# A change to a kernel

A Trainium2 kernel in Tile. Each change is traced through the code before it is run; then its result is given, and at the end why.

## The inputs

From the reference program:

~~~python
D_MODEL = 1024
BATCH = 1
SEQ = 512
DEPTH = 2
CTX_LEN = 256
GRID_W = 64
N_MIXERS = 4
MLP_HIDDEN = 4 * D_MODEL
N_MOD = 6
NORM_EPS = 1e-6
NEG_INF = -1e30
ATTN_HEADS = 16
ATTN_KV_HEADS = 4
ATTN_GROUP = ATTN_HEADS // ATTN_KV_HEADS
HEAD_DIM = D_MODEL // ATTN_HEADS
WINDOW = 128
ATTN_BLOCK = 128
ROPE_BASE = 10000.0
ROPE_AXIS_DIM = HEAD_DIM // 2
ROPE_FREQS = ROPE_AXIS_DIM // 2
GLA_HEADS = 4
GLA_KEY_DIM = D_MODEL // 2
GLA_VAL_DIM = D_MODEL
GLA_DK = GLA_KEY_DIM // GLA_HEADS
GLA_DV = GLA_VAL_DIM // GLA_HEADS
GLA_GATE_RANK = 16
GLA_TAU = 16.0
SCAN_CHUNK = 64
RWKV_HEAD_SIZE = 64
RWKV_HEADS = D_MODEL // RWKV_HEAD_SIZE
RWKV_DECAY_RANK = 64
RWKV_AAA_RANK = 64
RWKV_GATE_RANK = 128
RWKV_LN_EPS = 64e-5
L2_EPS = 1e-12
HGRN_EXPAND = 128
HGRN_HEADS = D_MODEL // HGRN_EXPAND
HGRN_FORGET_DIM = HGRN_HEADS * HGRN_EXPAND
HGRN_IN_DIM = D_MODEL // HGRN_HEADS
N_ATTN_LAYERS = (DEPTH + 3) // N_MIXERS
N_GLA_LAYERS = (DEPTH + 2) // N_MIXERS
DEPTH_2 = 1
CHUNK = 64
def setup_inputs(seed=0):
    out = dict(first_inputs(seed))
    for name, value in second_inputs(seed + 1).items():
        if name != "x":
            out[name + "_2"] = value
    return out
def setup_inputs(seed=0):
    import zlib
    import numpy as np
    out = dict(_drawn_inputs(seed))
    spreads = {}
    factors = {'g_post_mix': 3.098,
     'g_pre_mlp': 3.933,
     'g_post_mlp': 3.417,
     'attn_sink': 8.0,
     'gla_g_norm': 5.267,
     'mix_norm_gain_2': 5.508,
     'b_gate_2': 8.0,
     'q_gain_2': 8.0,
     'k_gain_2': 8.0,
     'rel_bias_2': 7.785,
     'ssm_lambda_re_2': 188.592,
     'ssm_lambda_im_2': 10.226,
     'ssm_log_step_2': 3.302,
     'ssm_b_re_2': 23.326,
     'ssm_b_im_2': 21.641,
     'ssm_c_re_2': 23.464,
     'ssm_c_im_2': 23.508,
     'b_glu_2': 36.629,
     'group_bias_2': 64.0,
     'expert_bias_2': 64.0,
     'ffn_norm_gain_2': 8.0}
    for name, (base, spread) in spreads.items():
        noise = np.random.default_rng([zlib.crc32(name.encode()), seed]).standard_normal(out[name].shape)
        drawn = base * np.exp(spread * noise) if base else spread * noise
        out[name] = jnp.asarray(drawn.astype(out[name].dtype))
    for name, factor in factors.items():
        out[name] = (out[name] * factor).astype(out[name].dtype)
    return out
~~~

## The kernel

This version passes the check below. Parts that the changes do not touch are left out, as marked.

~~~python
import math
from contextlib import ExitStack
import numpy as np
import concourse.bass as bass
import concourse.tile as tile
from concourse import mybir
from concourse.masks import make_identity
F32 = mybir.dt.float32
F32R = mybir.dt.float32r
BF = mybir.dt.bfloat16
I32 = mybir.dt.int32
U32 = mybir.dt.uint32
AF = mybir.ActivationFunctionType
ALU = mybir.AluOpType
AX = mybir.AxisListType
SP = mybir.EngineType.SP
P = 128
D = 1024
KC = 8
L = 512
NCTX = 256
NEG = -1e30
EPS = 1e-6
def _unit_in(w, c=256):
    k, n = w.shape
    return np.ascontiguousarray(
        w.reshape(k // P, P, n // c, c).transpose(2, 1, 0, 3).reshape(n // c, P, -1))
def _unit_out(w):
    k, n = w.shape
    return np.ascontiguousarray(
        w.reshape(k // 256, 2, P, n).transpose(0, 2, 1, 3).reshape(k // 256, P, -1))
def _cols(v):
    return np.ascontiguousarray(v.reshape(-1, P).T)
# ... lines 34 to 47 left out
    def __init__(self):
        self.parts, self.at, self.n = [], {}, 0
    def add(self, name, a):
        a = np.ascontiguousarray(a, np.float32).reshape(P, -1)
        self.at[name] = (self.n, a.shape[1])
        self.parts.append(a)
        self.n += a.shape[1]
    def array(self):
        return np.concatenate(self.parts, axis=1)
# ... lines 57 to 125 left out
class Kern:
    def __init__(self, tc, A, at):
        self.tc, self.nc, self.A, self.at = tc, tc.nc, A, at
        self.stack = ExitStack()
        e = self.stack.enter_context
        self.c = e(tc.tile_pool(name="const", bufs=1))
        self.w = e(tc.tile_pool(name="wstream", bufs=2))
        self.s = None
        self.t = e(tc.tile_pool(name="tiny", bufs=6))
        self.dram = e(tc.tile_pool(name="dram", bufs=1, space=bass.MemoryType.DRAM))
        self.p2 = e(tc.tile_pool(name="ps2", bufs=2, space=bass.MemoryType.PSUM))
        self.p1 = e(tc.tile_pool(name="ps1", bufs=4, space=bass.MemoryType.PSUM))
        nc = self.nc
        self.small = self.c.tile([P, A["small"].shape[1]], F32, name="small")
        nc.sync.dma_start(self.small, A["small"])
        self.ident = self.c.tile([P, P], F32, name="ident")
        make_identity(nc, self.ident)
        self.identb = self.c.tile([P, P], BF, name="identb")
# ... lines 144 to 146 left out
        self.mhalf = self.c.tile([P, 4], F32, name="mhalf")
        nc.vector.memset(self.mhalf, -0.5)
    def right(self, name, bufs=1):
        return self.tc.tile_pool(name=name, bufs=bufs, side=self.sides["right"])
    def left(self, name, bufs=1):
        return self.tc.tile_pool(name=name, bufs=bufs, side=self.sides["left"])
    def opened(self, pool):
        st = ExitStack()
        return st.enter_context(pool), st
    def scratch(self, side="right"):
        st = ExitStack()
        self.s = st.enter_context(self.tc.tile_pool(name="scratch", bufs=1, side=side))
        return st
    def residual(self, ctx):
        lat = self.stack.enter_context(self.left("xl"))
        return [(lat if i < 4 else ctx).tile([P, D], F32, name=self.nm("x")) for i in range(6)]
    def sm(self, name):
        a, n = self.at[name]
        return self.small[:, a:a + n]
    def nm(self, s):
        self.n += 1
        return f"{s}_{self.n}"
    def raw(self, ap, tag="raw"):
        r = self.w.tile([P, 2048], F32, tag=tag, name=self.nm("raw"))
        self.nc.sync.dma_start(r, ap)
        return r
    def unit(self, ap, r=None):
        r = self.raw(ap) if r is None else r
        hi = self.w.tile([P, 2048], F32R, tag="whi", name=self.nm("whi"))
        lo = self.w.tile([P, 2048], F32R, tag="wlo", name=self.nm("wlo"))
        self.nc.scalar.copy(hi, r)
        self.nc.vector.tensor_sub(lo, r, hi.bitcast(F32))
        return hi, lo
    def bank(self):
        return self.p1.tile([P, 512], F32, tag="b", name=self.nm("b"))
    def bank2(self):
        return self.p2.tile([P, 1024], F32, tag="b2", name=self.nm("b2"))
    def tiny(self, n, dt=F32):
        return self.t.tile([P, n], dt, tag=f"t{n}", name=self.nm("t"))
    def mm3(self, out, ah, al, bh, bl, start, stop):
        mm = self.nc.tensor.matmul
        mm(out, ah, bh, start=start, stop=False)
        mm(out, ah, bl, start=False, stop=False)
        mm(out, al, bh, start=False, stop=stop)
    def mm3s(self, outs, ah, al, bhs, bls, start, stop):
        mm = self.nc.tensor.matmul
        for o, b in zip(outs, bhs):
            mm(o, ah, b, start=start, stop=False)
        for o, b in zip(outs, bls):
            mm(o, ah, b, start=False, stop=False)
        for o, b in zip(outs, bhs):
            mm(o, al, b, start=False, stop=stop)
# ... lines 199 to 207 left out
        for _ in range(3):
# ... lines 209 to 212 left out
    def sumsq(self, x, n=D):
        ss = self.tiny(1)
        junk = self.s.tile([P, D], BF, tag="junk", name=self.nm("junk"))
        self.nc.scalar.activation(junk[:, :n], x, AF.Square, accum_out=ss)
        return ss
    def prenorm(self, x, scale, shift, h, col, wide=True):
# ... lines 219 to 221 left out
        xn = self.s.tile([P, D], F32, tag="xn", name=self.nm("xn"))
        nc.vector.tensor_scalar(xn, x, r, None, op0=ALU.mult)
        f = self.s.tile([P, KC, P], F32, tag="h", name=self.nm("h"))
# ... lines 225 to 239 left out
    def postnorm(self, x, y, gate):
        nc = self.nc
        ss2 = self.tiny(2)
        for n, b in enumerate(y):
            junk = self.s.tile([P, D], BF, tag="junk", name=self.nm("junk"))
# ... lines 245 to 248 left out
        for n, b in enumerate(y):
            d = slice(n * 512, n * 512 + 512)
            t = self.s.tile([P, 512], F32, tag="pn", name=self.nm("pn"), bufs=2)
            nc.vector.scalar_tensor_tensor(t, b, r, gate[:, d], op0=ALU.mult, op1=ALU.mult)
            nc.vector.tensor_add(x[:, d], x[:, d], t)
    def mod_init(self):
        nc = self.nc
        self.csil = self.c.tile([P, KC, 32], F32, name="csil")
        nc.vector.memset(self.csil, 0.0)
        nc.scalar.activation(self.csil[:, :, 0:2], self.sm("c").rearrange("p (k b) -> p k b", b=2), AF.Silu)
        self.modT = [self.c.tile([P, 48, 2], F32, name=f"modT{l}") for l in range(2)]
        self.aff = {}
    def mod_half(self, pool, l, m, half, tag="rows", raws=("raw", "raw"), own=None):
        nc = self.nc
        b = self.bank()
        for u in range(2):
            w = self.A[f"w_mod{l}"][4 * m + 2 * half + u]
            if own:
                r = own.tile([P, 2048], F32, tag="mraw", name=self.nm("raw"), bufs=4)
# ... lines 268 to 276 left out
        rows = pool.tile([P, 4, P], F32, tag=tag, name=self.nm("rows"), bufs=1)
# ... lines 278 to 287 left out
    def mod_affine(self, l, which, ks=slice(0, KC)):
        nc = self.nc
        m0 = 0 if which == "mix" else 3
        if (l, which) not in self.aff:
            self.aff[l, which] = [self.c.tile([P, 2, KC], F32, name=self.nm("aff")) for _ in range(2)]
        sc, sh = self.aff[l, which]
        gp = self.sm(f"g_pre_{which}{l}")
        at = lambda m: slice(8 * m + ks.start, 8 * m + ks.stop)
# ... lines 296 to 300 left out
    def mod_gate(self, l, which, b, pool):
        nc = self.nc
        m = 2 if which == "mix" else 5
        v = self.tiny(KC)
        nc.vector.tensor_mul(v, self.modT[l][:, 8 * m:8 * m + 8, b], self.sm(f"g_post_{which}{l}"))
        out = pool.tile([P, D], F32, tag=f"gate{b}", name=self.nm("gate"))
        ps = self.bank2()
        for k in range(KC):
            nc.tensor.matmul(ps[:, k * P:k * P + P], v[:, k:k + 1].to_broadcast([P, P]), self.ident,
                             start=True, stop=True)
        nc.scalar.copy(out, ps)
        return out
    def inproj(self, hs, unit, m, outs, kcs=KC):
        wh, wl = unit
        n = wh.shape[1] // kcs
        for kc in range(kcs):
            c = slice(kc * n + m * P, kc * n + m * P + P)
            self.mm3s(outs, wh[:, c], wl[:, c], [h[0][:, kc, :] for h in hs], [h[1][:, kc, :] for h in hs],
                      kc == 0, kc == kcs - 1)
    def natproj(self, h, t, unit, out, kcs=KC):
        wh, wl = unit
        n = wh.shape[1] // kcs
        d = slice(t * P, t * P + P)
        for kc in range(kcs):
            c = slice(kc * n, kc * n + n)
            self.mm3(out, h[0][:, kc, d], h[1][:, kc, d], wh[:, c], wl[:, c], kc == 0, kc == kcs - 1)
    def pair(self, pool, tag, shape):
        return tuple(pool.tile(shape, F32R, tag=tag + x, name=self.nm(tag)) for x in "hl")
def first_norm(K, h):
    nc, A = K.nc, K.A
    hi, lo = h
    K.mod_init()
    with K.left("start") as sp, K.scratch():
        xT = sp.tile([P, KC, NCTX + L], F32, name="xT")
        xs = []
        for i in range(6):
            xs.append(sp.tile([P, D], F32, tag="xi", name=K.nm("x"), bufs=6))
            nc.sync.dma_start(xs[i], A["ctx"][i] if i < 2 else A["x"][i - 2])
        def turned(i, x):
            r = K.rsqrt(K.sumsq(x), 1, D)
            nc.vector.tensor_scalar(x, x, r, None, op0=ALU.mult)
            b = K.bank2().rearrange("p (k t) -> p k t", k=KC)
            for kc in range(KC):
                nc.tensor.transpose(b[:, kc, :], x[:, kc * P:(kc + 1) * P], K.ident)
            nc.scalar.copy(xT[:, :, i * P:i * P + P], b)
        def affine(kc):
            f = xT[:, kc, :]
            nc.vector.tensor_scalar(f[:, :NCTX], f[:, :NCTX], sc[:, 1, kc:kc + 1], sh[:, 1, kc:kc + 1],
                                    op0=ALU.mult, op1=ALU.add)
            nc.scalar.activation(f[:, NCTX:], f[:, NCTX:], AF.Identity, scale=sc[:, 0, kc:kc + 1],
                                 bias=sh[:, 0, kc:kc + 1])
            nc.scalar.copy(hi[:, kc, :], f)
            nc.vector.tensor_sub(lo[:, kc, :], f, hi[:, kc, :].bitcast(F32))
# ... lines 354 to 366 left out
def layer0_attn(K):
    tc, nc, A = K.tc, K.nc, K.A
    st = ExitStack()
    rp = st.enter_context(K.right("rope"))
    rope = rp.tile([P, 2, L], F32, name="rope")
# ... lines 372 to 377 left out
    with ExitStack() as left:
        qp = left.enter_context(tc.tile_pool(name="qkv", bufs=1))
        Q = [qp.tile([P, NCTX + L], F32R, name=K.nm("Q")) for _ in range(16)]
        KH = [qp.tile([P, NCTX + L], F32R, name=K.nm("KH")) for _ in range(4)]
        KL = [qp.tile([P, NCTX + L], F32R, name=K.nm("KL")) for _ in range(4)]
        V = qp.tile([P, 6, 256], F32, name="v")
        mask = qp.tile([P, 2, P], BF, name="mask")
# ... lines 385 to 389 left out
        sk = qp.tile([P, 3, 16], BF, name="sk")
        sr = qp.tile([P, 16], F32, name="sr")
        sink3 = qp.tile([3, 16], BF, name="sink3")
        one3 = qp.tile([3, P], BF, name="one3")
# ... lines 394 to 401 left out
        with st:
            swap = [(i + 16) % 32 for i in range(32)]
            def qk_chunk(u, m, isq):
                b = K.bank2()
                K.inproj([hc, hl], u, m, [b[:, 0:NCTX], b[:, 512:1024]])
                s = 0.125 if isq else 1.0
                r = rp.tile([P, NCTX + L], F32, tag="r", name=K.nm("r"), bufs=2)
                t = rp.tile([P, L], F32, tag="rt", name=K.nm("rt"), bufs=2)
                nc.scalar.activation(r[:, :NCTX], b[:, :NCTX], AF.Copy, scale=s)
                nc.vector.stream_shuffle(t, b[:, 512:], swap)
                nc.vector.tensor_mul(t, t, rope[:, 1, :])
                nc.vector.scalar_tensor_tensor(r[:, NCTX:], b[:, 512:], s, rope[:, 0, :], op0=ALU.mult, op1=ALU.mult)
                nc.vector.scalar_tensor_tensor(r[:, NCTX:], t, s, r[:, NCTX:], op0=ALU.mult, op1=ALU.add)
                return r
# ... lines 416 to 437 left out
        K.ctx_pool, K.ctx_close = K.opened(K.right("xc"))
        K.opool = ExitStack()
        op = K.opool.enter_context(K.right("oT"))
        oc = op.tile([P, KC, NCTX], F32, name="oTc")
        ol = op.tile([P, KC, L], F32, name="oTl")
        mods = [(0, m, x) for m in (2, 3, 4, 5) for x in range(2)]
        mods += [(1, m, x) for m in (1, 0) for x in range(2)]
        with K.right("att", 2) as ap:
            def scores(qb, j):
# ... lines 447 to 455 left out
                if lat and j % 2 == 0:
                    three = K.w.tile([P, 2048], F32, tag="wlo", name=K.nm("p3"))[:, :1926]
                    three = three.rearrange("p (g n) -> p g n", g=3)
                for g in range(4):
                    h = 4 * j + g
                    S = K.bank2()
# ... lines 462 to 475 left out
                    elif lat or g % 2 == 0:
                        p = ap.tile([P, 642], F32, tag="p", name=K.nm("p"), bufs=10)
# ... lines 478 to 483 left out
                    yield
                done.append((qb, j, pr, den, [2 + w for w in range(w0, w1 + 1)] + [0, 1]))
            def values(*two):
                qb, j, _, _, tiles = two[0]
                nt = len(tiles)
                for _, _, _, den, _ in two:
                    nc.vector.reciprocal(den, den)
                O = K.bank()
                for c, kt in enumerate(tiles):
                    if c % 2 == 0:
                        n_t[0] += n_t[0] > 0
                        if n_t[0] % 3:
                            w = K.w.tile([P, 2048], F32, tag="whi", name=K.nm("pt"))
                        else:
                            w = ap.tile([P, 2048], F32, tag="pt", name=K.nm("pt"), bufs=1)
                    ts = []
                    for i, (_, _, pr, _, _) in enumerate(two):
                        T = K.bank()
                        for g in range(4):
                            nc.tensor.transpose(T[:, g * P:g * P + P], pr[g][:, c * P:c * P + P], K.ident)
                        x = (c % 2 * 2 + i) * 512
                        ts.append(w[:, x:x + 512])
                        if i:
                            nc.vector.tensor_copy(ts[i], T)
# ... lines 508 to 518 left out
                R = K.bank()
# ... lines 520 to 548 left out
def out_full(K, w_units, tiles, finish, side="right", pre=(), cut=KC - 1, loaded=None):
    nc = K.nc
    with K.tc.tile_pool(name="wres", bufs=1, side=K.sides[side]) as wp:
        def split(i, o, t):
            oh = wp.tile([P, KC, P], F32R, tag="oh", name=K.nm("oh"), bufs=2)
            ol = wp.tile([P, KC, P], F32R, tag="ol", name=K.nm("ol"), bufs=2)
            for kcs, x in o if isinstance(o, list) else [(slice(0, KC), o)]:
                nc.scalar.copy(oh[:, kcs], x[:, :, t * P:t * P + P])
                nc.vector.tensor_sub(ol[:, kcs], x[:, :, t * P:t * P + P], oh[:, kcs].bitcast(F32))
            return oh, ol
        us = [pre[u] if pre else K.unit(w_units[u]) for u in range(2)]
        now = split(*tiles[0])
        for u in range(2, 4):
            r = K.raw(w_units[u])
            hi, lo = (wp.tile([P, 2048], F32R, name=K.nm("wr")) for _ in range(2))
            nc.scalar.copy(hi, r)
            nc.vector.tensor_sub(lo, r, hi.bitcast(F32))
            us.append((hi, lo))
        us = [[x.rearrange("p (a b) -> p a b", a=2) for x in u] for u in us]
        if loaded:
            loaded()
        last = None
        for x, (i, _, _) in enumerate(tiles):
            oh, ol = now
            bs = [K.bank(), K.bank()]
            for kc in range(KC):
                wh, wl = us[kc // 2]
                n = [slice(0, 512), slice(512, 1024)]
                K.mm3s(bs, oh[:, kc, :], ol[:, kc, :], [wh[:, kc % 2, x] for x in n],
                       [wl[:, kc % 2, x] for x in n], kc == 0, kc == KC - 1)
                if kc == 0 and x + 1 < len(tiles):
                    now = split(*tiles[x + 1])
                if last and kc == cut:
# ... lines 582 to 584 left out
def mlp(K, l, hs, nts, finish, swap, side, split=False, filler=None):
    tc, nc, A = K.tc, K.nc, K.A
    NB = 16
    ntile = sum(nts)
    where = [(g, t) for g, n in enumerate(nts) for t in range(n)]
    with tc.tile_pool(name="mlp", bufs=1, side=side) as mp, tc.tile_pool(name="mlph", bufs=4, side=side) as hp:
        acc = [mp.tile([P, D], F32, name=K.nm("acc")) for _ in range(ntile)]
        hid = {}
        def first(b):
            u = K.unit(A[f"w_mlp_in{l}"][b])
            hid[b] = []
            for m in range(2):
# ... lines 597 to 604 left out
                for g, c, n, out in parts:
                    hh, hl = (x[:, c:c + n] for x in pairs[g])
                    f = hp.tile([P, nts[g] * P], F32, tag=f"hf{g}", name=K.nm("hf"), bufs=1)[:, :n]
# ... lines 608 to 610 left out
                    nc.vector.tensor_sub(hl, f, hh.bitcast(F32))
                hid[b].append(pairs)
        def second(blocks):
            us = [K.unit(A[f"w_mlp_out{l}"][b]) for b in blocks]
            ks = [(b, m) for b in blocks for m in range(2)]
            for i, (g, t) in enumerate(where):
                d = slice(t * P, t * P + P)
                bs = [K.bank(), K.bank()]
                for x, (b, m) in enumerate(ks):
# ... lines 620 to 622 left out
                    K.mm3s(bs, hh[:, d], hl[:, d], [wh[:, x] for x in n], [wl[:, x] for x in n],
                           x == 0, x == len(ks) - 1)
                for n in range(2):
                    a = acc[i][:, n * 512:n * 512 + 512]
                    if blocks[0] == 0:
                        nc.scalar.copy(a, bs[n])
                    else:
                        nc.vector.tensor_add(a, a, bs[n])
                if blocks[-1] == NB - 1 and i:
                    finish(i - 1, [acc[i - 1][:, :512], acc[i - 1][:, 512:]])
            if blocks[-1] == NB - 1:
                finish(i, [acc[i][:, :512], acc[i][:, 512:]])
        for b in range(NB):
            first(b)
            if 0 < b < NB - 1:
                second([b - 1])
            if filler and b == 1:
                z = hp.tile([P, nts[0] * P], F32, tag="hf0", name=K.nm("hf"), bufs=1)
# ... lines 641 to 644 left out
        swap()
        second([NB - 2, NB - 1])
def layer0(K):
    A = K.A
    oc, ol, w_o = layer0_attn(K)
    X = K.residual(K.ctx_pool)
# ... lines 651 to 655 left out
    pre = lambda i, sc, sh, wide=True: K.prenorm(X[i], sc[:, i // 4], sh[:, i // 4], h[i // 4], i % 4 * P, wide)
    with K.scratch(), K.right("gate") as gp:
        gates = []
        def finish(i, bs):
            if not gates:
                gates.extend(K.mod_gate(0, "mix", b, gp) for b in range(2))
            K.postnorm(X[i], bs, gates[i // 4])
            if i < 4:
                pre(i, sc, sh)
        def loads():
            for i, x in enumerate(X):
                K.nc.sync.dma_start(x, A["x"][i] if i < 4 else A["ctx"][i - 4])
        out_full(K, A["w_o0"], [(i, ol, i) for i in range(4)] + [(4 + i, oc, i) for i in range(2)], finish,
                 pre=w_o, loaded=loads)
    K.opool.close()
    h[1] = K.pair(h_close.enter_context(K.left("h1c")), "hc", [P, KC, NCTX])
    with K.scratch(), K.right("gate") as gp:
        for i in (4, 5):
            pre(i, sc, sh, False)
        gates2 = []
        def swap():
            gates2.extend(K.mod_gate(0, "mlp", b, gp) for b in range(2))
            h_close.close()
            hp, K.h_close = K.opened(K.left("h2l"))
            hcp, K.hc_close = K.opened(K.left("h2c"))
            h[:] = [K.pair(hp, "hl", [P, KC, L]), K.pair(hcp, "hc", [P, KC, NCTX])]
        def finish2(i, y):
            K.postnorm(X[i], y, gates2[i // 4])
            pre(i, sc1, sh1)
        mlp(K, 0, list(h), [4, 2], finish2, swap, "right")
    K.ctx_close.close()
    return X[:4], h
def layer1_mix(K, hl, hc):
    tc, nc, A = K.tc, K.nc, K.A
    v, a, mm = nc.vector, nc.scalar, nc.tensor.matmul
    s = 1.0 / 16.0
    K.opool = ExitStack()
    qk = K.opool.enter_context(K.right("glaqk"))
    zq = qk.tile([P, 4, L], F32, name="zq")
    zk = qk.tile([P, 4, NCTX + L], F32, name="zk")
    st = ExitStack()
    zp = st.enter_context(K.right("gla"))
    zv = zp.tile([P, 6, D], F32, name="zv")
    zd = zp.tile([P, NCTX + L], F32R, name="zd")
    wu = zp.tile([P, 2, 512], F32R, name="wu")
    def v_unit(c):
        u = K.unit(A["gla_in"][4 + c])
        d = slice(c * 256, c * 256 + 256)
        for t in (2, 3, 4, 5, 0, 1):
            b = K.bank()
            K.natproj(hc if t < 2 else hl, t if t < 2 else t - 2, u, b[:, :256])
            a.copy(zv[:, t, d], b[:, :256])
    with K.right("glaw") as wp:
        v_unit(0)
        v_unit(1)
        wf = wp.tile([P, 2, 512], F32, name="wu_f")
        wh = wp.tile([P, 2, 512], F32R, name="wu_h")
        nc.scalar.dma_start(wf, A["gla_up"])
        less = wp.tile([P, 1], F32, name="less")
# ... lines 715 to 723 left out
        wd = [wp.tile([P, KC, 96], t, name=K.nm("wd")) for t in (F32, F32R, F32R)]
# ... lines 725 to 750 left out
    K.hc_close.close()
    pp = st.enter_context(K.right("glap", 2))
    og = pp.tile([P, 4, D], F32, name="og", bufs=1)
    gn = pp.tile([P, 256], F32, name="gla_gn", bufs=1)
    nc.scalar.dma_start(gn, A["gla_gn"][None, :].to_broadcast([P, 256]))
    ones = pp.tile([P, NCTX], F32, name="ones", bufs=1)
    v.memset(ones, 1.0)
    reset = pp.tile([P, L], F32, name="reset", bufs=1)
# ... lines 759 to 761 left out
    def gate_unit(c, u):
        d = slice(c * 256, c * 256 + 256)
        for t in range(4):
            b = K.bank()
            K.natproj(hl, t, u, b[:, :256])
            v.tensor_copy(og[:, t, d], b[:, :256])
    def decays(h):
        out = []
        for d in range(2):
# ... lines 771 to 775 left out
            e = pp.tile([P, NCTX + L], F32, tag="e", name=K.nm("e"), bufs=1)
            g = e
            cu = pp.tile([P, NCTX + L], F32, tag="cu", name=K.nm("cu"), bufs=1)
# ... lines 779 to 784 left out
            m3 = pp.tile([P, 3, 4], F32, tag=f"m3{d}", name=K.nm("m3"), bufs=4)
# ... lines 786 to 798 left out
            q = pp.tile([P, L], F32, tag=f"q{d}", name=K.nm("qd"), bufs=4 - 3 * d)
            k = pp.tile([P, NCTX + L], F32, tag=f"k{d}", name=K.nm("ki"), bufs=4 - 3 * d)
# ... lines 801 to 806 left out
            v.tensor_mul(ko, k, zk[:, h, :])
            out.append((qo, ko, m3))
        return out
    def states(h, dec):
# ... lines 811 to 815 left out
        kc_ = hp.tile([P, 4, P], F32, tag="ktc", name=K.nm("ktc"), bufs=1)
        a.copy(kc_, chunks(b))
        kt = []
        for d in range(2):
            lo, e_lm = (0, 2) if d == 0 else (1, 0)
            ke = hp.tile([P, 3, P], F32, tag=f"ke{d}", name=K.nm("ke"), bufs=1)
# ... lines 822 to 826 left out
            x = hp.tile([P, 3, P], F32, tag=f"kt{d}", name=K.nm("ktl"), bufs=1)
            a.copy(x, chunks(b)[:, :3])
            kt.append((lo, x))
        AT = hp.tile([P, 4, P], F32, tag="AT", name=K.nm("AT"))
        Af, Ab = K.bank(), K.bank()
# ... lines 832 to 843 left out
        S = hp.tile([P, 2, 256], F32, tag="S0", name=K.nm("S"))
        a.copy(S, b.rearrange("p (d x) -> p d x", d=2))
        S = [S[:, 0], S[:, 1]]
        ST = [[None] * 4, [None] * 4]
        for n in range(4):
            if n < 3:
                b = K.bank()
            for d in range(2):
                c = n if d == 0 else 3 - n
                ST[d][c] = S[d]
                if n < 3:
                    mm(half(b, d), kt[d][1][:, c - kt[d][0]], zv[:, 2 + c, vs], start=True, stop=True)
                    S2 = hp.tile([P, 256], F32, tag=f"S{d}{n}", name=K.nm("S"))
# ... lines 857 to 859 left out
        for d in range(2):
            x = chunks(dec[d][0])
            v.tensor_mul(x, x, dec[d][2][:, 2 * d, :, None].to_broadcast([P, 4, P]))
            qs.append(x)
        return AT, ST, qs
    def output(h, AT, ST, qs):
        O = K.bank2()
        ss = K.tiny(4)
        vs = slice(h * 256, h * 256 + 256)
        for c in range(4):
# ... lines 870 to 873 left out
            junk = hp.tile([P, 256], BF, tag="jk", name=K.nm("jk"))
# ... lines 875 to 877 left out
        for c in range(4):
            y = hp.tile([P, 256], F32, tag="y", name=K.nm("y"), bufs=4)
            v.scalar_tensor_tensor(y, O[:, c * 256:c * 256 + 256], r[:, c:c + 1], og[:, c, vs],
                                   op0=ALU.mult, op1=ALU.mult)
            ys.append(y)
        return h, ys
    def turn(h, ys):
        for t, dst in ((0, zq[:, h, :]), (1, zk[:, h, NCTX:])):
            b = K.bank()
            for c in range(4):
                nc.tensor.transpose(b[:, c * P:c * P + P], ys[c][:, t * P:t * P + P], K.ident)
            a.copy(dst, b)
# ... lines 890 to 906 left out
    K.h_close.close()
    hp = st.enter_context(K.right("glah", 2))
    dbl = hp.tile([P, P], F32, name="dbl", bufs=1)
    v.tensor_scalar(dbl, K.ident, 1.0, None, op0=ALU.add)
    upper = hp.tile([P, P], F32, name="upper", bufs=1)
# ... lines 912 to 914 left out
    upi = hp.tile([P, P], I32, name="upi", bufs=1)
    v.tensor_copy(upi, upper)
    S, Y = {}, {}
    for h in range(6):
# ... lines 919 to 927 left out
        for i in range((2, 2, 1, 1, 1, 1)[h]):
            K.mod_half(hp, *mods.pop(0), tag="ktc", raws=(("whi", "wlo"), ("raw", "raw"))[i])
        if 1 <= h < 5:
            Y[h - 1] = output(h - 1, *S[h - 1])
# ... lines 932 to 937 left out
def layer1(K, X, h, ssm):
# ... lines 939 to 941 left out
    h3 = K.pair(hp, "hl", [P, KC, L])
    with K.scratch(), K.right("gate") as gp:
        gates = []
        def finish(i, bs):
            if not gates:
                gates.append(K.mod_gate(1, "mix", 0, gp))
            K.postnorm(X[i], bs, gates[0])
            K.prenorm(X[i], sc[:, 0], sh[:, 0], h3, i * P)
        out_full(K, K.A["w_o1"], [(i, oT, i) for i in range(4)], finish)
    K.opool.close()
    h = []
    with K.scratch(), K.right("gate") as gp:
        gates2 = []
        def swap():
            gates2.append(K.mod_gate(1, "mlp", 0, gp))
            t_close.close()
            h_close.close()
            hp, K.h_close = K.opened(K.left("h4"))
            h.extend(K.pair(hp, "hl", [P, KC, L]))
        def finish2(i, y):
            K.postnorm(X[i], y, gates2[0])
            K.prenorm(X[i], K.sm("mix_gain"), None, h, i * P)
        tp, t_close = K.opened(K.left("ssmt"))
        mlp(K, 1, [h3], [4], finish2, swap, "right", True, ssm.constants(tp))
    return h
class SSM:
    def __init__(self, K):
        self.K = K
        self.w1 = K.dram.tile([P, 2, 16, P], F32, name="ssm_w1")
        self.g = K.dram.tile([P, 2, 16, P], F32, name="ssm_g")
        self.k = K.dram.tile([16, 32, 15, 16], F32, name="ssm_k")
        self.a8 = K.c.tile([P, 2, 2, 16], F32, name="ssm_a8")
    def constants(self, tp):
        K = self.K
        nc, v, a = K.nc, K.nc.vector, K.nc.scalar
        tn = lambda *s: tp.tile([P] + list(s), F32, name=K.nm("st"), bufs=1)
# ... lines 978 to 982 left out
        B = tp.tile([P, 2, 16, 16], F32, name="ssm_b", bufs=1)
        C = tp.tile([P, 2, 16, 16], F32, name="ssm_c", bufs=1)
# ... lines 985 to 987 left out
        ki = tp.tile([P, 16], I32, name="ssm_ki", bufs=1)
        PR, PI = tn(9, 16), tn(9, 16)
# ... lines 990 to 997 left out
        def wrap(z):
            for cmp, s in ((ALU.is_gt, 1.0), (ALU.is_lt, -1.0)):
                v.tensor_scalar(t, z, s * math.pi, -s * 2 * math.pi, op0=cmp, op1=ALU.mult)
                add(z, z, t)
            v.tensor_scalar(z, z, 3.1415925, -3.1415925, op0=ALU.min, op1=ALU.max)
# ... lines 1003 to 1050 left out
        QR, QI = tn(8, 16), tn(8, 16)
# ... lines 1052 to 1058 left out
        W = w[:, :, 0:8]
        for part in range(2):
            F = tp.tile([P, 16, 8, 16], F32, tag="ssm_F", name=K.nm("F"), bufs=1)
# ... lines 1062 to 1066 left out
            for q in range(4):
# ... lines 1068 to 1070 left out
                f = tp.tile([P, 4, P], F32, tag="ssm_w", name=K.nm("w1"), bufs=2)
# ... lines 1072 to 1075 left out
        G = tn(2, 16, 9, 16)
# ... lines 1077 to 1090 left out
        bd = tp.tile([P, 2, 16, 32], F32, tag="ssm_F", name="ssm_bd", bufs=1)
# ... lines 1092 to 1102 left out
        kk = tp.tile([P, 4, P], F32, tag="ssm_w", name="ssm_kk", bufs=2)
        a.copy(kk, b.rearrange("p (q x) -> p q x", q=4))
        same = tn(16)
# ... lines 1106 to 1116 left out
    def inputs(self, zp, sp, u_rows):
        K = self.K
        nc, v, a = K.nc, K.nc.vector, K.nc.scalar
        ur = u_rows.rearrange("(j t) f -> j t f", t=8)
        UT = self.UT = zp.tile([P, 32, 64], F32, name="ssm_ut")
        Z = self.Z = zp.tile([P, 65, 2, 16], F32, name="ssm_z")
        v.memset(Z[:, 0], 0.0)
        for q in range(4):
            U = sp.tile([64, 8, P], F32, tag="ssm_u", name=K.nm("U"), bufs=1)
            nc.gpsimd.dma_start(U, ur[:, :, q * P:q * P + P])
            Ug = sp.tile([64, 8, 8, 16], F32, tag="ssm_ug", name=K.nm("Ug"), bufs=1)
# ... lines 1128 to 1132 left out
        for q in range(2):
            for part in range(2):
                w = sp.tile([P, 8, P], F32, tag="ssm_w1", name=K.nm("w1"), bufs=2)
# ... lines 1136 to 1142 left out
    def states(self, zp):
        v, Z = self.K.nc.vector, self.Z
        for j in range(1, 63):
            w = zp.tile([P, 2, 2, 16], F32, tag="ssm_t", name=self.K.nm("t"), bufs=2)
            v.tensor_mul(w, Z[:, j, :, None, :].to_broadcast([P, 2, 2, 16]), self.a8)
            v.tensor_add(Z[:, j + 1], Z[:, j + 1], w[:, 0])
            v.tensor_add(Z[:, j + 1], Z[:, j + 1], w[:, 1])
    def load(self, sp):
        nc = self.K.nc
        self.G = sp.tile([P, 2, 16, 2, P], F32, name="ssm_g2", bufs=1)
        self.W3 = sp.tile([P, 32, P], F32, name="ssm_w3", bufs=1)
        for part in range(2):
            for g in range(2):
                s = slice(64 * g, 64 * g + 64)
                nc.gpsimd.memset(self.G[s, part, :, 1 - g], 0.0)
                nc.sync.dma_start(self.G[s, part, :, g], self.g[s, part])
        for t in range(8):
            nc.sync.dma_start(self.W3[16 * t:16 * t + 16].rearrange("p g (t c) -> p g t c", t=8),
                              self.k[:, :, 7 - t:15 - t, :])
    def outputs(self, sp, Q, zT):
        K, Z, UT, G, W3 = self.K, self.Z, self.UT, self.G, self.W3
# ... lines 1164 to 1175 left out
        Y = sp.tile([P, 8, P], F32, tag="ssm_y", name=K.nm("Y"))
# ... lines 1177 to 1183 left out
def block2_mix(K, X, hl, ssm, out):
    tc, nc, A = K.tc, K.nc, K.A
    v = nc.vector
    u_d = K.dram.tile([512, 512], F32, name="u_rows")
    W = A["w_in2"]
    g_d = K.dram.tile([16, P, L], F32, name="gates_d")
    lo_, hi_ = slice(0, 64), slice(64, 128)
    with ExitStack() as left:
        yp = left.enter_context(K.left("b2y"))
        ya = K.pair(yp, "ya", [P, 4, L])
        zT = yp.tile([P, 4, L], F32, name="zT")
        sz, sz_close = K.opened(K.left("b2s"))
        zp, z_close = K.opened(K.left("b2"))
        qT = zp.tile([P, 4, L], F32, name="qT2")
        kT = zp.tile([P, 4, L], F32, name="kT2")
        V = zp.tile([P, 4, 512], F32, name="v2")
        with K.right("b2t", 2) as pp, K.right("b2i") as ip:
            qg = pp.tile([P, 64], F32, name="qg", bufs=1)
            v.tensor_scalar(qg, K.sm("q_gain"), 0.125, None, op0=ALU.mult)
            def u_unit(c):
                w = K.unit(W[c])
                for t in range(4):
                    b = K.bank()
                    K.natproj(hl, t, w, b[:, :256])
                    u = pp.tile([P, 256], F32, tag="u", name=K.nm("u"))
                    nc.scalar.copy(u, b[:, :256])
                    nc.gpsimd.dma_start(u_d[t * P:t * P + P, (c - 6) * 256:(c - 5) * 256], u)
            def qk_unit(c):
                w = K.unit(W[c])
                raw = pp.tile([P, 4, 4, 64], F32, tag="qr", name=K.nm("qr"))
                ss = K.tiny(16)
                for t in range(4):
# ... lines 1216 to 1219 left out
                    sq = pp.tile([P, 4, 64], F32, tag="sq", name=K.nm("sq"))
# ... lines 1221 to 1223 left out
            def qk_norm(c, raw, ss):
                r = K.rsqrt(ss, 16, 64)
                r3 = raw.rearrange("p t h d -> p (t h) d")
                v.tensor_mul(r3, r3, r[:, :, None].to_broadcast([P, 16, 64]))
                gn = qg if c < 2 else K.sm("k_gain")
                v.tensor_mul(r3, r3, gn[:, None, :].to_broadcast([P, 16, 64]))
                b = K.bank2().rearrange("p (m t) -> p m t", m=2)
                for m in range(2):
                    for t in range(4):
                        nc.tensor.transpose(b[:, m, t * P:t * P + P],
                                            raw[:, t, 2 * m:2 * m + 2].rearrange("p h d -> p (h d)"), K.ident)
                nc.scalar.copy((qT if c < 2 else kT)[:, 2 * (c % 2):2 * (c % 2) + 2, :], b)
            def v_unit(c):
                w = K.unit(W[c])
                d = slice((c - 4) * 256, (c - 3) * 256)
                for t in range(4):
                    b = K.bank()
                    K.natproj(hl, t, w, b[:, :256])
                    nc.scalar.copy(V[:, t, d], b[:, :256])
# ... lines 1243 to 1258 left out
        def gate_unit(c):
            w = K.unit(W[8 + c])
            for m in range(2):
                b = K.bank()
                K.inproj([hl], w, m, [b])
                gt = gpool.tile([P, L], F32, tag="g", name=K.nm("g"))
                nc.scalar.copy(gt, b)
                nc.gpsimd.dma_start(g_d[2 * c + m], gt)
                yield
        with K.right("at2", 2) as ap:
            def scores(h):
                TB = ap.tile([P, 512], F32, tag="tb", name=K.nm("tb"))
                nc.sync.dma_start(TB, A["rel"][h])
                nc.gpsimd.memset(TB[0:64, 448:512], NEG)
                s, o = (lo_, hi_) if h % 2 == 0 else (hi_, lo_)
                Q, KH, KL = (ap.tile([P, L], F32R, tag=x, name=K.nm(x), bufs=1) for x in ("Q2", "KH2", "KL2"))
# ... lines 1275 to 1282 left out
                for qt in range(4):
# ... lines 1284 to 1286 left out
                    S = Sb[:, qt % 2 * 512:qt % 2 * 512 + 512]
# ... lines 1288 to 1290 left out
                    sc = ap.tile([P, L], F32, tag="s", name=K.nm("s"))
# ... lines 1292 to 1295 left out
                    p = ap.tile([P, n], F32, tag=f"p{qt}", name=K.nm("p"), bufs=3)
                    nc.scalar.activation(p, sc[:, :n], AF.Exp, bias=nm, accum_out=den[:, qt:qt + 1])
                    pr.append(p)
                    yield
                done.append((h, pr, den))
            def values(*two):
                for h, pr, den in two:
# ... lines 1303 to 1305 left out
                O = K.bank()
                for kt in range(4):
                    d = slice(kt * P, 512)
                    pt = ap.tile([P, 2, 512], F32, tag="pt", name=K.nm("pt"))
                    for i, (h, pr, _) in enumerate(two):
                        T = K.bank()
# ... lines 1312 to 1325 left out
            def gates(c0, c1):
                for c in range(c0, c1):
                    yield from gate_unit(c)
# ... lines 1329 to 1346 left out
        K.opool = ExitStack()
        op = K.opool.enter_context(K.right("mT"))
        mT = op.tile([P, KC, L], F32, name="mT")
        gs = left.enter_context(K.right("gload", 4))
        def branch(w, y, m, f, row):
            b = K.bank()
            K.inproj([y], w, m, [b], kcs=4)
            g = gs.tile([P, L], F32, tag="g", name=K.nm("g"))
            nc.sync.dma_start(g, g_d[row])
            nc.scalar.activation(g, g, AF.Sigmoid, bias=bg[:, row:row + 1])
            return b, g
# ... lines 1358 to 1366 left out
        sz_close.close()
        ys = K.pair(left.enter_context(K.left("b2o")), "ys", [P, 4, L])
        with K.left("ssmz", 2) as sp:
            z = K.pair(sp, "z", [P, 4, L])
# ... lines 1371 to 1373 left out
            for f in range(4):
                b = K.bank()
                K.inproj([z], wg, f, [b], kcs=4)
                g = sp.tile([P, L], F32, tag="gl", name=K.nm("gl"))
# ... lines 1378 to 1389 left out
    def fin(i, bs):
        for n in range(2):
            d = slice(n * 512, n * 512 + 512)
            v.tensor_add(X[i][:, d], X[i][:, d], bs[n])
        if i == 0:
            for n in range(moe.NA):
                moe.fetch(n // 3, n % 3)
        moe.row(X[i], i)
# ... lines 1398 to 1400 left out
class Moe:
    CAP = 128
    EXTRA, MOST = 3, 7
    def __init__(self, K, out):
        self.K, self.out = K, out
        nc, v, gp = K.nc, K.nc.vector, K.nc.gpsimd
        CAP, MOST = self.CAP, self.MOST
        self.st = ExitStack()
        self.mp = self.st.enter_context(K.left("moe"))
        self.wp = self.st.enter_context(K.left("moew"))
        self.xp = self.st.enter_context(K.left("moex", 2))
        self.h_d = K.dram.tile([L, D], F32, name="h_rows")
        self.more = None
        one = self.one
        self.slots = one("slots", [P, P], BF)
        gp.iota(self.slots, pattern=[[1, P]], base=0, channel_multiplier=0, allow_small_or_imprecise_dtypes=True)
# ... lines 1417 to 1427 left out
        self.before = one("before", [P, P], BF)
        gp.memset(self.before, 1.0)
        gp.affine_select(self.before, self.before, pattern=[[1, P]], compare_op=ALU.is_gt, fill=0.0, base=0,
                         channel_multiplier=-1)
# ... lines 1432 to 1441 left out
        self.raws = {}
        self.n = self.nhi = 0
    NA, NB = 5, 5
    def one(self, name, shape, dt=F32):
        return self.mp.tile(shape, dt, name=name)
    def fetch(self, e, u, src=None, after=None):
        i = self.n % (self.NA + self.NB + 2)
        pool, bufs = (self.wp, self.NA) if i < self.NA else (self.K.w, 2) if i < self.NA + 2 else (self.more, self.NB)
        r = pool.tile([P, 2048], F32, tag="raw", name=self.K.nm("raw"), bufs=bufs)
        if after is not None:
            self.K.nc.vector.tensor_copy(r[:, 0:1], after)
        self.K.nc.sync.dma_start(r, self.K.A["w_e"][e, u] if src is None else src)
        self.raws[e, u] = r
        self.n += 1
    def row(self, x, t):
        K = self.K
        nc, v = K.nc, K.nc.vector
        d = slice(t * P, t * P + P)
        xT = self.xp.tile([P, KC, P], F32R, tag="xl", name=K.nm("xT")).bitcast(F32)
        b = K.bank2().rearrange("p (k t) -> p k t", k=KC)
        for k in range(KC):
            nc.tensor.transpose(b[:, k, :], x[:, k * P:k * P + P], K.ident)
        nc.scalar.copy(xT, b)
        ss = K.tiny(1)
        junk = self.xp.tile([P, D], BF, tag="junk", name=K.nm("junk"), bufs=1)
        nc.scalar.activation(junk, x, AF.Square, accum_out=ss)
        r = K.rsqrt(ss, 1, D)
        b = K.bank()
        for k in range(KC):
            nc.tensor.matmul(b[:, :20], xT[:, k, :], self.wr[:, k, :], start=k == 0, stop=k == KC - 1)
        v.scalar_tensor_tensor(self.lg[:, t, :], b[:, :20], r, K.sm("r_bias"), op0=ALU.mult, op1=ALU.add)
        h = self.xp.tile([P, KC, P], F32R, tag="xh", name=K.nm("h")).bitcast(F32).rearrange("p k t -> p (k t)")
        v.scalar_tensor_tensor(h, x, r, self.gain, op0=ALU.mult, op1=ALU.mult)
        nc.gpsimd.dma_start(self.h_d[d, :], h)
        nc.gpsimd.dma_start(self.out[d, :], x)
        self.last_h = h
    def route(self):
        K, one = self.K, self.one
        nc, v, a = K.nc, K.nc.vector, K.nc.scalar
        CAP, MOST = self.CAP, self.MOST
# ... lines 1482 to 1484 left out
        def softmax_num(x, e):
            v.tensor_reduce(m4, x, axis=AX.X, op=ALU.max)
            v.tensor_sub(e, x, bc(m4))
            a.activation(e, e, AF.Exp)
        def first_max(x, oh):
            v.tensor_reduce(m4, x, axis=AX.X, op=ALU.max)
            v.tensor_tensor(oh, x, bc(m4), op=ALU.is_equal)
            v.tensor_mul(oh, oh, self.pref[:, None, :].to_broadcast([P, 4, 4]))
            v.tensor_reduce(s4, oh, axis=AX.X, op=ALU.max)
            v.tensor_tensor(oh, oh, bc(s4), op=ALU.is_equal)
# ... lines 1495 to 1512 left out
        E = E4.rearrange("p x t e -> p (x t) e")
# ... lines 1514 to 1532 left out
        def placed(name, at, which, n, values):
# ... lines 1534 to 1537 left out
            for i, (parts, out, add) in enumerate(values):
                m = one(f"{name}{i}", [P, len(parts), 8, n], BF)
                for j, q in enumerate(parts):
                    v.tensor_mul(m[:, j], which, q[:, :, None].to_broadcast([P, 8, n]))
                d = o[:, i * n:i * n + n]
                for k in range(8):
                    for j in range(len(parts)):
                        nc.tensor.matmul(d, oh[:, k, :], m[:, j, k, :], start=k + j == 0, stop=k + j == 6 + len(parts))
                v.tensor_scalar(out, d, add, None, op0=ALU.add)
                yield
        N = 16 + MOST
        self.tab, self.wts = one("tab", [P, N], I32), one("wts", [P, N])
        w3 = one("w3", [P, 3, 8], BF)
        ids = [self.ids[:, j] for j in range(2)], self.tab, float(L)
        ws = [w3[:, j] for j in range(3)], self.wts, 0.0
        main = placed("oh", rank, E, 16, [(p, o[:, :16], a) for p, o, a in (ids, ws)])
# ... lines 1554 to 1599 left out
        yield from placed("ohx", q, which, MOST, [(p, o[:, 16:], a) for p, o, a in (ids, ws)])
    def gather(self, s, xe):
        at = bass.IndirectOffsetOnAxis(ap=self.tab[:, s:s + 1], axis=0)
        self.K.nc.gpsimd.indirect_dma_start(out=xe, out_offset=None, in_=self.h_d, in_offset=at, bounds_check=L - 1,
                                            oob_is_err=False)
        return xe, at
    def rows_in(self, pool, xe):
        K = self.K
        nc = K.nc
        x = K.pair(self.xp, "x", [P, KC, P])
        b = K.bank2().rearrange("p (k t) -> p k t", k=KC)
        for k in range(KC):
            nc.tensor.transpose(b[:, k, :], xe[:, k * P:k * P + P], K.ident)
        nc.scalar.copy(x[0], b)
        nc.vector.tensor_sub(x[1], b, x[0].bitcast(F32))
        return x
    def split(self, r):
        K = self.K
        pool = self.more if self.nhi % 3 == 2 else K.w
        self.nhi += 1
        hi, lo = (pool.tile([P, 2048], F32R, tag=t, name=K.nm(t)) for t in ("whi", "wlo"))
        K.nc.scalar.copy(hi, r)
        K.nc.vector.tensor_sub(lo, r, hi.bitcast(F32))
        return hi, lo
    def hidden(self, pool, x, unit, w, between=None):
        K = self.K
        b = K.bank()
        for k in range(KC):
            if k % 4 == 0:
                wh, wl = unit(k // 4)
            if k == 4 and between:
                between()
            c = slice((k % 4) * 512, (k % 4) * 512 + 512)
            K.mm3(b, x[0][:, k, :], x[1][:, k, :], wh[:, c], wl[:, c], k == 0, k == KC - 1)
        g = pool.tile([P, 256], F32, tag="g", name=K.nm("g"))
        K.nc.scalar.activation(g, b[:, :256], AF.Silu)
        K.nc.vector.scalar_tensor_tensor(g, g, w, b[:, 256:], op0=ALU.mult, op1=ALU.mult)
        return g
    def turn(self, pool, g):
        K = self.K
        b = K.bank()
        for k in range(2):
            K.nc.tensor.transpose(b[:, k * P:k * P + P], g[:, k * P:k * P + P], K.ident)
        gg = K.pair(pool, "g", [P, 2, P])
        bv = b[:, :256].rearrange("p (k t) -> p k t", k=2)
        K.nc.scalar.copy(gg[0], bv)
        K.nc.vector.tensor_sub(gg[1], bv, gg[0].bitcast(F32))
        return gg
    def down(self, g, unit, y, at):
        K = self.K
        b = K.bank2()
        bs = [b[:, :512], b[:, 512:]]
        wh, wl = unit(2)
        for k in range(2):
            n = [slice(k * D, k * D + 512), slice(k * D + 512, k * D + D)]
            K.mm3s(bs, g[0][:, k, :], g[1][:, k, :], [wh[:, x] for x in n], [wl[:, x] for x in n], k == 0, k == 1)
        K.nc.scalar.copy(y, b)
        K.nc.gpsimd.indirect_dma_start(out=self.out, out_offset=at, in_=y, in_offset=None, compute_op=ALU.add,
                                       bounds_check=L - 1, oob_is_err=False)
    def finish(self, X):
        K = self.K
        nc, tc, A = K.nc, K.tc, K.A
        EXTRA, MOST = self.EXTRA, self.MOST
        N = 16 + EXTRA
        mo = ExitStack()
        self.more = mo.enter_context(K.right("moer"))
        pool = mo.enter_context(K.right("moep", 2))
        XE = X[:2] + [self.xp.tile([P, KC, P], F32R, tag="xl", name=K.nm("xe")).bitcast(F32).rearrange("p k t -> p (k t)")]
        Y = X[2:]
        A3 = len(XE)
        r = self.route()
        n0, n1, n2 = self.NA + 2, self.NA + 5, self.NA + self.NB + 2
        for i in range(self.NA, n1):
            self.fetch(i // 3, i % 3, after=self.last_h[:, 0:1] if i >= n0 else None)
        next(r)
        for x in XE:
            nc.gpsimd.memset(x, 0.0)
        tab = {s: self.gather(s, XE[s]) for s in range(A3)}
        for _ in r:
            pass
        regs = {}
        for i in range(self.n, 3 * N):
            e, u = i // 3, i % 3
            src = None
            if e >= 16:
                if e not in regs:
                    regs[e] = nc.values_load(self.xe_i[0:1, e - 16:e - 15], engines=(SP,), min_val=0, max_val=15)
                src = A["w_e"][bass.ds(regs[e], 1), u].rearrange("o p x -> (o p) x")
            self.fetch(e, u, src, XE[0][:, 0:1] if i < n2 else None)
        unit = lambda e: lambda u: self.split(self.raws[e, u])
        x = {0: self.rows_in(pool, tab[0][0])}
        g = {}
        for e in range(N + 1):
            if e < N:
                if e + A3 < N:
                    tab[e + A3] = self.gather(e + A3, XE[e % A3])
                def rows():
                    x[e + 1] = self.rows_in(pool, tab[e + 1][0])
                g[e] = self.hidden(pool, x[e], unit(e), self.wts[:, e:e + 1], rows if e + 1 < N else None)
            if e:
                self.down(g[e - 1], unit(e - 1), Y[e % 2], tab[e - 1][1])
# ... lines 1701 to 1703 left out
        with tc.If(n_x > EXTRA):
            for s in range(EXTRA, MOST):
                e = nc.values_load(self.xe_i[0:1, s:s + 1], engines=(SP,), min_val=0, max_val=15)
                src = A["w_e"][bass.ds(e, 1)]
                unit = lambda u: K.unit(src[:, u].rearrange("o p x -> (o p) x"))
                t = self.gather(16 + s, XE[0])
                w = self.wts[:, 16 + s:17 + s]
                g = self.turn(pool, self.hidden(pool, self.rows_in(pool, t[0]), unit, w))
                self.down(g, unit, Y[0], t[1])
        mo.close()
        self.st.close()
def program(tc, A, at, out):
    K = Kern(tc, A, at)
    X, h = layer0(K)
    ssm = SSM(K)
    h = layer1(K, X, h, ssm)
    K.sides = {"left": "right", "right": "left"}
    block2_mix(K, X, h, ssm, out).finish(X)
    K.stack.close()
def kernel(**inputs):
    import concourse.bacc as _bacc
    from concourse.bass_utils import run_bass_kernel_spmd as _run
    laid, at = prep(inputs)
    nc = _bacc.Bacc("TRN2", target_bir_lowering=False, num_devices=1)
    arrays, A = {}, {}
    for name, a in laid.items():
        a = np.ascontiguousarray(a)
        arrays[f"in_{name}_dram"] = a
        A[name] = nc.dram_tensor(f"in_{name}_dram", a.shape, mybir.dt.from_np(a.dtype), kind="ExternalInput").ap()
    out = nc.dram_tensor("out_0_dram", (L, D), F32, kind="ExternalOutput").ap()
# ... lines 1734 to 1738 left out
~~~

## The check

Each version is built for the chip and then run in the instruction-level simulator with its race detector on. The run must end, and the outputs must be finite and agree with the reference within bounds. A version can fail by a data race, a semaphore race, a deadlock, NaN or inf, wrong values, a read of memory that it has not written, or a refusal by the build. The simulator fills memory that was never written with NaN and refuses most reads of bytes that still belong to an earlier tile. Tile gives a tile its slot at its first write; tiles of one tag take their slots in the order in which the code first writes them, while other ready work may be reordered; a deadlock over slots is found when the kernel is built.

## Change 1, to the kernel above

~~~diff
--- before.py
+++ after.py
@@ -1664,13 +1664,14 @@
         mo = ExitStack()
         self.more = mo.enter_context(K.right("moer"))
         pool = mo.enter_context(K.right("moep", 2))
-        XE = X[:2] + [self.xp.tile([P, KC, P], F32R, tag="xl", name=K.nm("xe")).bitcast(F32).rearrange("p k t -> p (k t)")]
-        Y = X[2:]
-        A3 = len(XE)
         r = self.route()
         n0, n1, n2 = self.NA + 2, self.NA + 5, self.NA + self.NB + 2
         for i in range(self.NA, n1):
             self.fetch(i // 3, i % 3, after=self.last_h[:, 0:1] if i >= n0 else None)
+        B = X[:4] + [self.xp.tile([P, KC, P], F32R, tag=t, name=K.nm("xy")).bitcast(F32).rearrange("p k t -> p (k t)")
+                     for t in ("xl", "xl", "xh", "xh")]
+        XE, Y = B[:3], B[3:]
+        A3 = len(XE)
         next(r)
         for x in XE:
             nc.gpsimd.memset(x, 0.0)
@@ -1697,7 +1698,7 @@
                     x[e + 1] = self.rows_in(pool, tab[e + 1][0])
                 g[e] = self.hidden(pool, x[e], unit(e), self.wts[:, e:e + 1], rows if e + 1 < N else None)
             if e:
-                self.down(g[e - 1], unit(e - 1), Y[e % 2], tab[e - 1][1])
+                self.down(g[e - 1], unit(e - 1), Y[e % len(Y)], tab[e - 1][1])
             if e < N:
                 g[e] = self.turn(pool, g[e])
         n_x = nc.values_load(self.xe_i[0:1, MOST:MOST + 1], min_val=0, max_val=MOST)
~~~

### Trace

1. The diff, hunk by hunk.
- Hunk 1: the buffer lists move below the first `fetch` loop. `B` is `X[:4]` plus four new tiles of pool `xp` (bufs 2), tags "xl", "xl", "xh", "xh". `XE = B[:3]` is X0, X1, X2. `Y = B[3:]` is X3, xlA, xlB, xhA, xhB. Before, XE was X0, X1 and one "xl" tile, and Y was X2, X3.
- Hunk 2: `down` writes `Y[e % len(Y)]`, so `e % 5` replaces `e % 2`.

2. Space and shapes. `row` already allocates tags "xl" and "xh" in `xp` as [P, KC, P] F32R, 4096 bytes a partition, two slots each. No tag grows. Each new view is [P, 1024] F32, the shape of X[i], and matches `b = K.bank2()` [P, 1024]. `A3` stays 3.

3. XE. X2 becomes a gather target. `nc.gpsimd.memset(x, 0.0)` writes it before `gather(2, XE[2])`. Its earlier readers in `row` (transposes, Square, the `scalar_tensor_tensor` that makes `h`, the DMA to `self.out`) touch the same tile, so Tile orders the memset after them. Skipped out-of-bounds rows hold zeros or an earlier gather's finite rows, never unwritten bytes.

4. The tags "xh" and "xl" have a second user. `rows_in` calls `K.pair(self.xp, "x", [P, KC, P])`, and `pair` builds tags `tag + x for x in "hl"`: "xh" and "xl" in the same pool `xp`. Every x[e] therefore takes one "xh" slot and one "xl" slot out of two. Question: do the new long-lived Y tiles leave a slot for them?

5. The passing version. The `xe` tile held one "xl" slot from its memset until the end. The x[e] lo halves cycled through the single remaining slot. So one long-lived tile per tag is tolerated; two are a different matter.

6. First writes, N = 16 + 3 = 19, e = 0..19. `down` runs for e ≥ 1 and writes `y` with `K.nc.scalar.copy(y, b)`.
- e=1: Y[1] = xlA. e=2: Y[2] = xlB. e=3: Y[3] = xhA. e=4: Y[4] = xhB. e=5: Y[0] = X3.
- xlA is written at e = 1, 6, 11, 16 and xlB at e = 2, 7, 12, 17. xhA is written at 3, 8, 13, 18 and xhB at 4, 9, 14, 19.
A tile is released only after its last access, so xlA holds its slot from e=1 to e=16, and xlB from e=2 to e=17.

7. The "xl" slots by hand, in the order of first writes.
- Before the loop: x[0].lo takes slot a, once the xT tiles of `row` are released.
- e=0: `rows()` at k == 4 inside `hidden(0)` writes x[1].lo into slot b. x[0] is released after the k=7 matmuls.
- e=1: inside `hidden(1)`, x[2].lo takes slot a. x[1] is released when `hidden(1)` ends. `down` gives slot b to xlA, held until e=16.
- e=2: inside `hidden(2)`, x[3].lo needs a slot while x[2].lo is still read by k=4..7. Ready work may be reordered, so these matmuls can finish first, as in the passing version. x[3].lo then takes slot a.
- e=2, `down`: xlB needs a slot. Slot b is held by xlA. Slot a frees after the matmuls of `hidden(3)`, which read x[3]. If these run ahead, xlB takes slot a, held until e=17. If they cannot run ahead, the stall is already here.
- e=3: x[4].lo is first written after xlB in code order, `nc.vector.tensor_sub(x[1], b, x[0].bitcast(F32))`. Both slots are held.

8. Is the wait a cycle? Slot b frees after xlA's last access, the scatter DMA of `down` at e=16. The earlier write of xlA at e=6 carries `g[5]`; the write of X3 at e=5 carries `g[4]`, which needs x[4]. xlA's write at e=16 needs g[15], from x[15].lo, which is first written after x[4].lo in the tag's order. Slot a likewise waits on xlB at e=17, which needs x[16].lo. So x[4].lo waits for a release that depends on later tiles of its own tag. No reordering breaks this, since three tiles of the tag must be live together in two slots.

9. "xh" has the same shape of fault: xhA from e=3 and xhB from e=4 would hold both slots, and x[6].hi would find none. It lies behind step 8. Also `self.last_h` is read in `fetch` before any of these first writes, so it is released in time.

10. Remaining places. Each Y tile is written whole before its scatter reads it. The `If` block uses XE[0] = X0 and Y[0] = X3, both written earlier. `Activation` writing the F32 bitcast view of an F32R tile also appears in `row` (`nc.scalar.copy(xT, b)`); no matmul reads a Y tile as F32R. `route` and the end of `finish` are partly left out and are not needed here.

11. Weighing. The slot cycle on tag "xl" follows from printed lines and holds on every schedule. It is a deadlock over slots, found when the kernel is built, before any simulated access. The forecast is a deadlock.

Verdict before the run: it deadlocks (chance of passing: 3 in 100).

### Result

The version deadlocked.

~~~text
DeadlockException: Deadlock detected!
Tile raw_2842_17689 (needed by I-17690, InstDMACopy from kernel.py::1453) is waiting for a slot of tag 'raw' of pool 'wstream' (bufs=2); all of that tag's slots are held by raw_2830_17665, raw_2831_17667.
Tile whi_2946_18171 (needed by I-18173, InstTensorCopy from kernel.py::1621) is waiting for a slot of tag 'whi' of pool 'moer' (bufs=1); all of that tag's slots are held by whi_2931_18091.
Tile x_2921_18032 (needed by I-18043, InstTensorTensor from kernel.py::1614) is waiting for a slot of tag 'xl' of pool 'moex' (bufs=2); all of that tag's slots are held by xy_2816_17419, xy_2817_17420.
Tile raw_2839_17683 (needed by I-17684, InstDMACopy from kernel.py::1453) is waiting for a slot of tag 'raw' of pool 'moew' (bufs=5); all of that tag's slots are held by raw_2827_17659, raw_2828_17661, raw_2829_17663, raw_2837_17679, raw_2838_17681.
Tile x_2935_18111 (needed by I-18122, InstTensorCopy from kernel.py::1613) is waiting for a slot of tag 'xh' of pool 'moex' (bufs=2); all of that tag's slots are held by x_2920_18031, xy_2818_17421.
Tile whi_2948_18187 (needed by I-18189, InstTensorCopy from kernel.py::1621) is waiting for a slot of tag 'whi' of pool 'wstream' (bufs=2); all of that tag's slots are held by whi_2933_18107, whi_2940_18140.
Tile b2_2939_18139 (needed by I-18144, InstMatmult from kernel.py::194) is waiting for a slot of tag 'b2' of pool 'ps2' (bufs=2); all of that tag's slots are held by b2_2922_18033, b2_2937_18113.
Tile raw_2844_17693 (needed by I-17694, InstDMACopy from kernel.py::1453) is waiting for a slot of tag 'raw' of pool 'moer' (bufs=5); all of that tag's slots are held by raw_2832_17669, raw_2833_17671, raw_2834_17673, raw_2835_17675, raw_2836_17677.
If the tiles on a line above must be live at the same time, raise bufs= for their tag or give some of them another tag.
  line 1735, in kernel: with tile.TileContext(nc, schedule_with_timeline_sim=True) as tc:
~~~

## Trying a fix

Steps 7 and 8 found it: the line for tag 'xl' shows x_2921_18032 barred by xy_2816_17419 and xy_2817_17420, two long-lived entries of `Y`. Step 9's "xh" shortage, xy_2818_17421, is mended too by taking only one such tile per tag.

~~~diff
--- before.py
+++ after.py
@@ -1670,5 +1670,5 @@
             self.fetch(i // 3, i % 3, after=self.last_h[:, 0:1] if i >= n0 else None)
         B = X[:4] + [self.xp.tile([P, KC, P], F32R, tag=t, name=K.nm("xy")).bitcast(F32).rearrange("p k t -> p (k t)")
-                     for t in ("xl", "xl", "xh", "xh")]
+                     for t in ("xl", "xh")]
         XE, Y = B[:3], B[3:]
         A3 = len(XE)
~~~

`Y` keeps three buffers, X3 and one tile of each tag. Each tag retains one slot through which `rows_in` can pass x[e], as "xl" did in the passing version; `Y[e % len(Y)]` follows the new length. The new risk is "xh": x[e+1]'s hi copy must now wait for the last matmuls of `hidden(e)`, so ScalarE's later `split` copies must be reordered ahead. No space is added. Chance of passing: 88 in 100.

The patched version passed the check.

The run confirms, in the simulator and not on a chip, that one long-lived tile per tag leaves room for x[e]. The patch cures the fault. It gives up two of five `Y` buffers and, once the "xh" one is written, a second slot for the hi halves. "ScalarE's later `split` copies must be reordered ahead" is false: `unit(k // 4)` at k == 4 precedes `between()` in code order. The message's "xh" line is not yet the shortage of step 9, as the try has it: one slot is held by xy_2818_17421 and the other by x_2920_18031, the hi half whose lo half x_2921_18032 waits for an "xl" slot. The "xh" cycle was not run alone.

## Why change 1 failed

Tiles that must be live together need enough bufs or another tag, as the message's closing hint says, and a tile is released only after its last access. Before the change the `Y` buffers were X2 and X3, outside pool `xp`. Only `xe` was long-lived there, which left one "xl" slot and both "xh" slots to `rows_in`.

On a chip. The build stops while the instructions are being ordered, so no program exists and nothing reaches a chip.

The trace in hindsight. Step 5 overstates one point: `xe` did not hold its slot until the end, since its last gather (s = 17) is issued at e=14 and read by `rows()` at e=16; the conclusion of that step stands, and the patched version bears it out for both tags. Steps 4, 7 and 8 decided the case. The message settles the branch that step 7 left open: both "xl" slots are held by xy tiles, so xlB did get its slot and the stall was not at e=2. Step 9's cycle was not reached, since only one xy tile held an "xh" slot at the deadlock. The verdict rested on no left-out line.

To carry over. When a change borrows a pool tag for buffers that live across a loop, find every other user of that tag, including tags built by string concatenation such as `tag + x`. Count the tiles that must be live together against bufs.
